# A change to a kernel

A Trainium2 kernel in raw Bass. Each change is traced through the code before it is run; then its result is given, and at the end why.

## The inputs

From the reference program:

~~~python
D_MODEL = 1024
BATCH = 1
SEQ = 256
DEPTH = 1
MEM_TOKENS = 256
EPS = 1e-6
MLA_HEADS = 8
MLA_NOPE = 64
MLA_ROPE = 32
MLA_V = 64
MLA_Q_RANK = 256
MLA_KV_RANK = 128
ROPE_BASE = 10000.0
Q_BLOCK = 128
HY_WIDTH = D_MODEL - MLA_HEADS * MLA_V
HY_ORDER = 2
HY_DIRS = 2
HY_BANDS = 16
HY_EMB = 1 + 2 * HY_BANDS
HY_FFN = 64
HY_TARGET = 1e-2
HY_FAST_PCT = 0.3
HY_SLOW_PCT = 1.5
OFF_Q = 0
OFF_KV = OFF_Q + MLA_Q_RANK
OFF_KR = OFF_KV + MLA_KV_RANK
OFF_HY = OFF_KR + MLA_ROPE
IN_COLS = OFF_HY + 3 * HY_WIDTH
MEM_HEADS = 4
MEM_HEAD_DIM = D_MODEL // MEM_HEADS
N_GROUPS = 4
EXPERTS_PER_GROUP = 8
TOP_K_IN_GROUP = 2
D_EXPERT = 256
D_MIX = D_MODEL
D_LRU = D_MIX // 2
D_ATTN = D_MIX - D_LRU
N_LRU_BLOCKS = 8
LRU_BLOCK = D_LRU // N_LRU_BLOCKS
CONV_WIDTH = 4
LRU_C = 8.0
N_HEADS = 8
HEAD_DIM = D_ATTN // N_HEADS
MOBA_BLOCK = 256
MOBA_TOPK = 3
Q_CHUNK = 32
REL_BUCKETS = 32
REL_MAX_DIST = 128
N_EXPERTS = N_GROUPS * EXPERTS_PER_GROUP
EXPERT_TOPK = 2
MOE_ROWS = 128
N_MOD = 6
def setup_inputs(seed=0):
    out = dict(first_inputs(seed))
    for name, value in second_inputs(seed + 1).items():
        if name != "x":
            out[name + "_2"] = value
    return out
def setup_inputs(seed=0):
    import zlib
    import numpy as np
    out = dict(_drawn_inputs(seed))
    spreads = {}
    factors = {'q_norm_g': 2.975,
     'hy_freq': 5.737,
     'attn_out_g': 3.166,
     'hy_out_g': 2.954,
     'cross_norm_g': 8.0,
     'mem_norm_g': 5.685,
     'ffn_norm_g': 3.702,
     'b_route_group': 7.656,
     'b_route_expert': 4.25,
     'final_norm_g': 20.798,
     'b_ada_2': 3.617,
     'conv_b_2': 8.0,
     'w_gate_a_2': 3.259,
     'b_gate_a_2': 64.0,
     'b_gate_x_2': 23.312,
     'rel_bias_2': 2.814,
     'norm_lru_g_2': 94.589,
     'norm_attn_g_2': 79.118,
     'ln1_b_2': 2.69,
     'b_router_group_2': 38.42,
     'b_router_expert_2': 60.756,
     'ln2_b_2': 2.76}
    for name, (base, spread) in spreads.items():
        noise = np.random.default_rng([zlib.crc32(name.encode()), seed]).standard_normal(out[name].shape)
        drawn = base * np.exp(spread * noise) if base else spread * noise
        out[name] = __import__('jax').numpy.asarray(drawn.astype(out[name].dtype))
    for name, factor in factors.items():
        out[name] = (out[name] * factor).astype(out[name].dtype)
    return out
~~~

## The kernel

This version passes the check below. Parts that the changes do not touch are left out, as marked.

~~~python
from contextlib import ExitStack
import concourse.bass as bass
import numpy as np
from concourse import mybir
F32 = mybir.dt.float32
F32R = mybir.dt.float32r
I32 = mybir.dt.int32
ALU = mybir.AluOpType
ACT = mybir.ActivationFunctionType
AXX = mybir.AxisListType.X
P = 128
S = 256
D = 1024
KD = D // P
TT = S // P
H1, NOPE, ROPE, VD = 8, 64, 32, 64
# ... lines 17 to 21 left out
XH, XHD = 4, 256
# ... lines 23 to 25 left out
NPAIR = 2 * S
WIN = 64
SORTED = NPAIR + WIN
# ... lines 29 to 59 left out
def _tables():
# ... lines 61 to 85 left out
    scale = (NOPE + ROPE) ** -0.5
# ... lines 87 to 89 left out
    th = 2 * np.pi * tt * ff / (2 * S)
# ... lines 91 to 117 left out
UNITS = [("filt", 2048 + 2048 + 512 + 256 + 256 + 64 + 64), ("lat", KD * LAT), ("hy0", KD * HW), ("hy1", KD * HW), ("hy2", KD * HW),
         ("mla", 2 * H1 * P + H1 * NOPE + H1 * VD)] \
    + [(f"ada{i}", 4096) for i in range(6)] \
# ... lines 121 to 127 stand in the diff
GU = 2 * KD * FE
FEAT = S + 2 * FFN
STAGES = [("f1", 1), ("f2", 1), ("f3_0", 4), ("hT", 4), ("sp0", 5), ("f3_1", 4), ("lat", 2), ("sp1", 5),
# ... lines 131 to 133 left out
for _h in range(H1):
# ... lines 135 to 142 left out
for _h in range(XH):
    STAGES += ([(f"ada{6 + _h}", 1)] if _h < 2 else []) + [(f"xT{_h}", 1)] \
        + ([(f"adac{6 + _h}", 1)] if _h < 2 else []) + ([(f"xs{_h + 2}", 1)] if _h + 2 < XH else []) + [(f"xv{_h}", 1)]
STAGES += [("mo", 4)]
def _moe_stages(b):
    ada = [[(f"ada{i}", 1), (f"adac{i}", 1)] if b == 1 else [] for i in (8, 9)]
    return [(f"rT{b}", 4), (f"rt{b}", 1)] + ada[0] + [(f"cnt{b}", 1)] + ada[1] + [("bias", 1)] * (b == 1) + [(f"gx{b}", 8), (f"swT{b}", 2)] \
        + [("g2r", 2)] * (b == 2) + [(f"yTa{b}", 4), (f"sct{b}", 4), (f"yTb{b}", 4)]
# ... lines 151 to 162 stand in the diff
for _name, _w, *_at in STAGES:
    for _j in range(_w):
# ... lines 165 to 169 left out
for _s, _st in (("mk", "mk"), ("mv", "mv"), ("wo", "wo"), ("mq", "mq"), ("mo", "mo")):
    LAST.update({f"{_s}0": (_st, 1), f"{_s}1": (_st, 3)})
LAST.update({f"ada{_i}": (f"adac{_i}", 0) for _i in range(12)})
# ... lines 173 to 185 stand in the diff
    n = 0
    for name, w in order:
        if name == tag:
            return n + (w if t is None else t + 1)
        n += w
    raise KeyError(tag)
def two_blocks(nc, A, out):
    ctx = ExitStack()
    with ctx:
        def sb(name, shape, dt=F32):
            return ctx.enter_context(nc.sbuf_tensor(name, shape, dt))
        made = {}
        def sem(name):
            if name not in made:
                made[name] = ctx.enter_context(nc.semaphore(name))
            return made[name]
        tab = sb("tab", [P, NTAB])
# ... lines 203 to 209 stand in the diff
        biasr, zero32 = [keep[:, 0:36], keep[:, 36:72]], keep[:, 72:104]
        mod = sb("mod", [P, 48])
        cm = sb("cm", [P, KD, 32])
# ... lines 213 to 226 left out
        HT = three(HTf[:, :], KD)
        XN = three(XNf[:, :], TT)
# ... lines 229 to 231 left out
            return col[0:rows, COL_AT[name] + k:COL_AT[name] + k + w]
        ident, ones, stack = T("ident"), T("ones"), T("stack")
# ... lines 234 to 240 stand in the diff
            return arena[:, at:at + n]
        dft = area(0, 2048)
# ... lines 243 to 268 left out
        low_x, low_m = three(XNf[:, :], KD), three(area(12288, 2048), KD)
# ... lines 270 to 280 left out
        xn_high = three(area(KD * SORTED + NPAIR, 2048), TT)
        xn_low = three(area(KD * SORTED + NPAIR + 2048, 2048), TT)
        ytok_low = three(area(at + 1536, NPAIR // P * D), NPAIR // P)
        diag2, g2row = three(HTf[:, 0:1024], KD), HTf[:, 1024:2048]
# ... lines 285 to 291 left out
        xc, rg, ig, aa, th, hh, gy, sq = [three(area(3072 + 1024 * i, 1024), 4) for i in range(8)]
        diag1 = three(area(10240, 1024), KD)
# ... lines 294 to 296 left out
        score = area(15872, 384)
# ... lines 298 to 302 left out
        def take(pe, stage, j=0):
            b, use = place(stage, j)
            assert use == taken[b], (stage, j, taken)
            taken[b] += 1
            if use:
                pe.wait_ge(sem(f"bank_free{b}"), use)
            return bank[b]
        def full(last, stage, j=0):
            last.then_inc(sem(f"bank_full{place(stage, j)[0]}"), 1)
        def got(eng, stage, j=0):
            b, use = place(stage, j)
            eng.wait_ge(sem(f"bank_full{b}"), use + 1)
            return bank[b]
        def free(last, stage, j=0):
            last.then_inc(sem(f"bank_free{place(stage, j)[0]}"), 1)
        def ready(eng, stage, j=0):
            b, use = place(stage, j)
            eng.wait_ge(sem(f"bank_free{b}"), use + 1)
# ... lines 321 to 342 left out
        def R(ap):
            return bass.AP(rounded[ap.tensor.name], ap.offset, ap.ap)
# ... lines 345 to 351 left out
        def high(act, name, chunks):
            arrived(act, name)
            for c in chunks:
                if c >= 2:
                    if name in ("wp0", "wp1") and c == 3:
                        got(act, f"wpa{name[2]}", 1)
                    else:
                        act.wait_ge(sem("w_used"), 2 * SPLIT.index(name) + c - 1 - (name == "wp1"))
                w, h = part_at(name, c)
                nc.scalar.activation(R(h), w, ACT.Copy).then_inc(sem("w_high"), 1)
        def low(dve, name, chunks):
            for c in chunks:
                dve.wait_ge(sem("w_high"), chunks_to(name, c))
                w, h = part_at(name, c)
                nc.vector.tensor_tensor(R(w), w, R(h), ALU.subtract).then_inc(sem("w_low"), 1)
# ... lines 367 to 375 left out
        nmax, rsum, rinv = three(stat(16), H1), three(stat(16), H1), three(stat(16), H1)
        xmax, xsum, xinv = three(stat(8), XH), three(stat(8), XH), three(stat(8), XH)
        amax, asum, ainv = three(stat(16), H1), three(stat(16), H1), three(stat(16), H1)
        bn_ = [[stat(12) for _ in range(TT)] for _ in range(4)]
        mv_ = [three(stat(4), TT) for _ in range(4)]
# ... lines 381 to 386 stand in the diff
        L = three(route(72), TT)
        gmx, gex, gsum, pgrp = route(2), three(route(8), TT), route(2), route(2)
# ... lines 389 to 453 left out
        def _(pe):
# ... lines 455 to 458 left out
                    pe.wait_ge(sem("normed"), upto(NORMS, ready_sem, t))
# ... lines 460 to 464 left out
            def banks_of(stage):
                return [(stage, j) for j in range(4)]
# ... lines 467 to 499 left out
            def channel_chunk(stage, u, name, c, ps, x, x_low, src):
                ready(pe, *src[c])
                pe.wait_ge(sem("w_low"), chunks_to(name, c))
                wl, wh = part_at(name, c)
                for a in range(2):
                    k = 2 * c + a
                    for i in range(4):
                        o = slice(i * P, (i + 1) * P)
                        last = three_pass(ps[i // 2][:, (i % 2) * S:(i % 2 + 1) * S],
                                          ((wh[:, a, o], wl[:, a, o]), (x[:, k, :], x_low[:, k, :])),
                                          k == 0 and i % 2 == 0, k == KD - 1 and i % 2 == 1)
                        if k == KD - 1 and i % 2:
                            full(last, stage, 2 * u + i // 2)
                if c < 2:
                    last.then_inc(sem("w_used"), 1)
# ... lines 515 to 677 left out
                        pe.wait_ge(sem("normed"), upto(NORMS, "ao_n" if j < 2 else "z_n", t))
# ... lines 679 to 740 left out
                pe.wait_ge(sem("xn_low"), TT * b)
# ... lines 742 to 878 left out
            def gate_row(stage, dg, ready_sem):
                pe.wait_ge(sem(ready_sem), 1)
                for j in range(2):
                    ps = take(pe, stage, j)
                    full(mm(ps[:, :], ones, dg[:, 4 * j:4 * j + 4, :].rearrange("p a b -> p (a b)"),
                            start=True, stop=True), stage, j)
# ... lines 885 to 909 left out
            def first_scores(c):
                if c == 1:
                    all_ready("aq", 2)
# ... lines 913 to 918 stand in the diff
                    wp_ps[u] = [take(pe, f"wpa{u}", t) for t in range(TT)]
                pe.wait_ge(sem("w_low"), chunks_to(f"wp{u}", c))
                wl, wh = part_at(f"wp{u}", c)
                for a in range(2):
                    i = 2 * c + a
                    for t in range(TT):
                        tok = slice(t * P, (t + 1) * P)
                        last = three_pass(wp_ps[u][t][:, :], ((loT[:, i, tok], lo_low[:, i, tok]), (wh[:, a, :], wl[:, a, :])),
                                          i == 0, i == 3)
                        if i == 3:
                            full(last, f"wpa{u}", t)
                if c == 0:
                    last.then_inc(sem("w_used"), 1)
# ... lines 932 to 943 left out
            def token_sums(stage, src):
                ps = take(pe, stage)
                for t in range(TT):
# ... lines 947 to 969 stand in the diff
                for c in range(3):
                    last = tr(ps[:, c * P:(c + 1) * P], prob2[:, h % 2, c * P:(c + 1) * P], ident)
                full(last, f"aT{h}")
                if h + 2 < H1:
# ... lines 974 to 984 left out
                if h % 2:
# ... lines 986 to 992 stand in the diff
            token_sums("ass", th)
# ... lines 994 to 998 left out
        def _(act):
            A_ = nc.scalar.activation
            steps = [0]
            def link(ins):
                steps[0] += 1
                ins.then_inc(sem("act_step"), 1)
                act.wait_ge(sem("act_step"), steps[0])
            squared = [0]
            def square(junk_, src, total):
# ... lines 1008 to 1010 left out
                A_(junk_, src, ACT.Square, accum_out=total).then_inc(sem("squares"), 1)
# ... lines 1012 to 1029 left out
            A_(mod[:, 0:8], C("c_2", 0, 8), ACT.Silu).then_inc(sem("silu_c"), 1)
# ... lines 1031 to 1042 left out
            def hyena_conv(third):
                if third:
                    got(act, f"hyT{third - 1}", 1)
                for j in range(2):
                    ps = got(act, f"hy{third}", j)
                    for a in range(2):
                        i = 4 * third + 2 * j + a
                        A_(conv_t[:, 2 * j + a, :], ps[:, a * S:(a + 1) * S], ACT.Identity,
                           scale=C("hy_conv_w", 12 + i), bias=C("hy_conv_b", i)).then_inc(sem("mid_tap"), 1)
# ... lines 1052 to 1060 left out
            def high_evac(stage, dst, n, scale, bias=None):
                for j in range(n):
                    ps = got(act, stage, j)
                    for a in range(2):
                        k = 2 * j + a
                        src = ps[:, a * S:(a + 1) * S]
                        if scale is None:
                            last = A_(R(dst[:, k, :]), src, ACT.Copy)
                        elif bias is None:
                            last = A_(R(dst[:, k, :]), src, ACT.Copy, scale=scale(k))
                        else:
                            last = A_(R(dst[:, k, :]), src, ACT.Identity, scale=scale(k), bias=bias(k))
                    last.then_inc(sem("x_high"), 1)
# ... lines 1074 to 1117 left out
            for h in range(H1):
# ... lines 1119 to 1124 left out
                for t in range(TT):
                    last = A_(prob[:, h % 2, t, :], ps[:, t * S:(t + 1) * S], ACT.Exp, bias=nmax[:, h, t:t + 1],
                              accum_out=rsum[:, h, t:t + 1])
# ... lines 1128 to 1166 left out
                A_(R(oT[:, 2 * h:2 * h + 2, :]), three(ps[:, :], 2), ACT.Copy).then_inc(sem("x_high"), 1)
            for h in range(XH):
# ... lines 1169 to 1172 left out
                for t in range(TT):
                    last = A_(prob[:, h % 2, t, :], ps[:, t * S:(t + 1) * S], ACT.Exp, bias=xmax[:, h, t:t + 1],
                              scale=float(XHD ** -0.5), accum_out=xsum[:, h, t:t + 1])
# ... lines 1176 to 1193 left out
            def moe(b):
# ... lines 1195 to 1202 left out
                    A_(R(xn_high[:, t, :]), XN[:, t, :], ACT.Copy).then_inc(sem("xn_high"), 1)
# ... lines 1204 to 1222 left out
                for j in range(2):
                    ps = got(act, f"swT{b}", j)
                    for a in range(2):
                        last = A_(spare[:, 2 * j + a, :], ps[:, a * S:(a + 1) * S], ACT.Copy,
                                  accum_out=pair_w[:, 2 * j + a:2 * j + a + 1])
                    last.then_inc(sem("x_high"), 1)
# ... lines 1229 to 1259 left out
                with act.If(n > 0):
                    with act.Fori(0, n) as j:
                        act.wait_ge(sem(f"extra_gu{b}"), j + 1)
                        A_(gu_sb, gu_bank[:, :], ACT.Copy).then_inc(sem(f"extra_gs{b}"), 1)
# ... lines 1264 to 1266 left out
                        A_(d_sb[:, 0:512], d_bank[0][:, :], ACT.Copy).then_inc(sem(f"extra_d{b}"), 1)
                if b == 1:
                    link(A_(dev_f, ones[:, 0:TT], ACT.Sqrt))
                for j in range(8):
                    ps = got(act, (f"yTa{b}", f"yTb{b}")[j // 4], j % 4)
                    A_(R(ytok[:, j // 2, (j % 2) * 512:(j % 2 + 1) * 512]), ps[:, :], ACT.Copy,
                       scale=pair_w[:, j // 2:j // 2 + 1]).then_inc(sem("x_high"), 1)
            moe(1)
            def deviation(t):
                act.wait_ge(sem("moments"), t + 1)
                ready(act, "sct1", 2 * t + 1)
                A_(dev_u[:, t:t + 1], mv_[0][:, t, 1:2], ACT.Sqrt, bias=eps_f[:, t:t + 1]).then_inc(sem("dev"), 1)
# ... lines 1279 to 1287 left out
            A_(dev_f, eps_f, ACT.Sqrt, scale=float(1 / (EPS2 * ALPHA ** 2))).then_inc(sem("dev"), 1)
            act.wait_ge(sem("bias_out"), 16)
            for o, nk in ((0, S), (S, P)):
# ... lines 1291 to 1297 stand in the diff
            high(act, "win2", (0, 1))
            for j in range(2):
                ps = got(act, "xl", j)
                for a in range(2):
                    i = 2 * j + a
                    A_(xc[:, i, :], ps[:, a * S:(a + 1) * S], ACT.Identity, scale=C("conv_w_2", 12 + i),
                       bias=C("conv_b_2", i)).then_inc(sem("last_tap"), 1)
# ... lines 1305 to 1316 left out
            for i in range(4):
                A_(th[:, i, :], rg[:, i, :], ACT.Tanh, scale=sp8[:, i:i + 1])
            high(act, "win3", (3,))
# ... lines 1320 to 1329 stand in the diff
                    got(act, f"aT{h - 2}")
                A_(prob2[:, h % 2, 0:P], score[:, 0:P], ACT.Exp, bias=amax[:, h, 0:1],
                   accum_out=asum[:, h, 0:1]).then_inc(sem("a_prob"), 1)
                A_(prob2[:, h % 2, P:P + S], score[:, P:P + S], ACT.Exp, bias=amax[:, h, 1:2],
                   accum_out=asum[:, h, 1:2]).then_inc(sem("a_prob"), 1)
            def attention_out(i):
                ps = got(act, f"ap{i}")
                if i == 0:
                    act.wait_ge(sem("lru_in"), 1)
# ... lines 1339 to 1381 stand in the diff
        def _(dve):
            V = nc.vector
            steps = [0]
            def link(ins):
                steps[0] += 1
                ins.then_inc(sem("dve_step"), 1)
                dve.wait_ge(sem("dve_step"), steps[0])
# ... lines 1389 to 1392 left out
            def normalised(tag, src, dst, rstd, done):
                dve.wait_ge(sem("roots"), upto(ROOTS, tag))
                for t in range(TT):
                    V.tensor_scalar(dst(t), src(t), rstd[:, t:t + 1], None, ALU.mult).then_inc(sem("normed"), 1)
                norm_done(done)
            def moments_of(i, t):
                link(V.bn_stats(bn_[i][t][:, 0:6], X[:, t, 0:512]))
                link(V.bn_stats(bn_[i][t][:, 6:12], X[:, t, 512:1024]))
                V.bn_aggr(mv_[i][:, t, :], bn_[i][t][:, :].rearrange("p (a b) -> p a b", a=2)).then_inc(sem("moments"), 1)
            def moments(i):
# ... lines 1403 to 1417 left out
            x_highs = [0]
            def low_evac(stage, hi, dst, n, scale, bias=None, early=True):
# ... lines 1420 to 1424 left out
                    dve.wait_ge(sem("x_high"), x_highs[0])
# ... lines 1426 to 1528 left out
            dve.wait_ge(sem("roots"), upto(ROOTS, "lkv"))
# ... lines 1530 to 1634 left out
            def x_out(h):
                ps = got(dve, f"xv{h}")
                x_highs[0] += 1
                dve.wait_ge(sem("x_high"), x_highs[0])
# ... lines 1639 to 1664 left out
            def moe(b):
                if b == 1:
                    normalised("r", lambda t: X[:, t, :], lambda t: XN[:, t, :], rstd_r, "xn_r1")
                    gain, shift = (lambda k: C("ffn_norm_g", k)), None
# ... lines 1669 to 1674 stand in the diff
                lg = three(ps[:, 0:128], TT)[:, :, 0:G + NE]
                free(V.tensor_tensor(L, lg, biasr[b - 1].unsqueeze(1).broadcast_to([P, TT, G + NE]), ALU.add), f"rt{b}")
# ... lines 1677 to 1693 left out
                V.tensor_tensor(m2, i2, m1, ALU.subtract).then_inc(sem("e_diff"), 1)
# ... lines 1695 to 1727 left out
                if b == 1:
                    modulation(9)
# ... lines 1730 to 1735 stand in the diff
                        last = V.tensor_scalar(xsT[:, k, 0:NPAIR], ps[:, :], gain(k), None, ALU.mult)
# ... lines 1737 to 1739 left out
                for j in range(2):
                    ps = got(dve, f"swT{b}", j)
                    x_highs[0] += 1
                    dve.wait_ge(sem("x_high"), x_highs[0])
# ... lines 1744 to 1854 left out
                for j in range(8):
# ... lines 1856 to 1858 left out
                    dve.wait_ge(sem("x_high"), x_highs[0])
# ... lines 1860 to 1864 left out
            def gained(j):
                ps = got(dve, "sct1", j)
                if j % 2 == 0:
                    dve.wait_ge(sem("squares"), upto(SQUARES, "f", j))
                cols = slice((j % 2) * 512, (j % 2 + 1) * 512)
                V.tensor_tensor(X[:, j // 2, cols], ps[:, :], ROW[:, cols], ALU.mult).then_inc(sem("f_gain"), 1)
            def gained_moments(t):
                dve.wait_ge(sem("f_gain"), 2 * t + 2)
                moments_of(0, t)
                dve.wait_ge(sem("squares"), upto(SQUARES, "f", 2 * t + 1))
# ... lines 1875 to 1879 left out
            def block2_start(t):
                dve.wait_ge(sem("dev"), t + 1)
                link(V.reciprocal(rstd_n[0][:, t:t + 1], dev_u[:, t:t + 1]))
                V.tensor_scalar(XN[:, t, :], X[:, t, :], mv_[0][:, t, 0:1], rstd_n[0][:, t:t + 1],
                                ALU.subtract, ALU.mult).then_inc(sem("normed"), 1)
# ... lines 1885 to 1892 left out
            block2_start(1)
# ... lines 1894 to 1902 stand in the diff
            dve.wait_ge(sem("dev"), TT + 1)
            V.reciprocal(scale_f, dev_f)
            low(dve, "win0", (2, 3))
            low(dve, "win2", (0, 1))
# ... lines 1907 to 1927 left out
            low(dve, "win3", (2, 3))
            dve.wait_ge(sem("decay"), 1)
            for j in range(2):
# ... lines 1931 to 1941 stand in the diff
                return bass.AP(ap.tensor, ap.offset + step * (n - 1), [*ap.ap[:-1], [-step, n]])
            def a_max(h):
                ps = got(dve, f"as{h}")
                if h >= 1:
                    dve.wait_ge(sem("a_prob"), TT * h)
# ... lines 1947 to 1955 stand in the diff
                for t, cols in enumerate((slice(0, P), slice(P, P + S))):
                    p = prob2[:, h % 2, cols]
                    V.tensor_scalar(p, p, ainv[:, h, t:t + 1], None, ALU.mult).then_inc(sem("a_norm"), 1)
            def attention_low(i):
                ps = got(dve, f"ap{i}")
                x_highs[0] += 1
                dve.wait_ge(sem("x_high"), x_highs[0])
# ... lines 1963 to 1965 left out
            def wp_lru(u):
                cols = slice(u * 512, (u + 1) * 512)
                for t in range(TT):
                    ps = got(dve, f"wpa{u}", t)
                    link(V.scalar_tensor_tensor(out=mix[t], in0=ps[:, :], scalar=rstd_a[:, 2 + t:3 + t],
                                                in1=g1row[:, cols], op0=ALU.mult, op1=ALU.mult))
                    x = X[:, t, cols]
                    free(V.scalar_tensor_tensor(out=x, in0=x, scalar=scale_f[:, t:t + 1], in1=mix[t], op0=ALU.mult, op1=ALU.add),
                         f"wpa{u}", t)
                for t in range(TT):
                    ready(dve, f"wpa{u}", t)
            def wp_attention(t):
                for u in range(2):
# ... lines 1979 to 1982 left out
                    free(V.tensor_tensor(X[:, t, cols], X[:, t, cols], mix[u], ALU.add), f"wpb{t}", u)
# ... lines 1984 to 1999 stand in the diff
                    dve.wait_ge(sem("a_even"), h // 2)
# ... lines 2001 to 2063 stand in the diff
                    before(t)
                    moments_of(i, t)
                    dve.wait_ge(sem("rows"), rows)
                    dve.wait_ge(sem("moments"), MOMENTS.index((i, t)) + 1)
                    link(V.scalar_tensor_tensor(out=X[:, t, :], in0=X[:, t, :], scalar=mv_[i][:, t, 0:1],
                                                in1=ROW[:, 0:1024], op0=ALU.subtract, op1=ALU.mult))
                dve.wait_ge(sem("roots"), upto(ROOTS, f"ln{i}"))
# ... lines 2071 to 2090 left out
        def _(pool):
            G_ = nc.gpsimd
            steps = [0]
            def link(ins):
                steps[0] += 1
                ins.then_inc(sem("pool_step"), 1)
                pool.wait_ge(sem("pool_step"), steps[0])
            order = []
            def rooted(tag):
                order.append(tag)
                assert tuple(order) == tuple(n for n, _ in ROOTS[:len(order)])
                pool.wait_ge(sem("roots"), len(order))
            def root(waits, sums, out_, width, eps, done):
                for s in waits:
                    pool.wait_ge(sem("squares"), upto(SQUARES, s))
                link(G_.tensor_scalar(out_, sums, 1.0 / width, eps, ALU.mult, ALU.add))
                G_.tensor_tensor(out_, out_, half_neg[:, 0:out_.shape[1]], ALU.pow).then_inc(sem("roots"), 1)
                rooted(done)
# ... lines 2109 to 2113 left out
            G_.memset(h2[64:65, :], 1.0).then_inc(sem("h2_one"), 1)
            pool.wait_ge(sem("h2_one"), 1)
            for n, m in enumerate((krb[:, :, :], cm[:, :, :], zero32)):
                G_.memset(m, 0.0).then_inc(sem("zeros"), 1)
# ... lines 2118 to 2127 left out
            for n in range(ORDER):
# ... lines 2129 to 2134 left out
                for t in range(TT):
                    G_.tensor_tensor(skip_z[:, t, :], Z[:, t, :], skip[:, n, :], ALU.mult).then_inc(sem("skip_z"), 1)
                    pool.wait_ge(sem("skip_z"), TT * n + t + 1)
            root(["ao"], ssq_o[:, 0:2], rstd_o[:, 0:2], HW, EPS1, "ao")
            root(["m"], ssq_m, rstd_m, D, EPS1, "m")
            root(["z"], ssq_o[:, 2:4], rstd_o[:, 2:4], HW, EPS1, "z")
            root(["c"], ssq_c, rstd_c, D, EPS1, "c")
            for j in range(2):
# ... lines 2143 to 2155 stand in the diff
            G_.memset(relb[BUCKETS:BUCKETS + 1, :], NEG).then_inc(sem("mask_row"), 1)
            pool.wait_ge(sem("mask_row"), 1)
            pool.wait_ge(sem("moments"), TT)
# ... lines 2159 to 2161 left out
            broadcast_row(ROW[:, 0:1024], "ln1_g_2", D, "rows")
            broadcast_row(ROW[:, 1024:2048], "ln1_b_2", D, "rows")
# ... lines 2164 to 2181 stand in the diff
                pool.dma_start(out[t * P:(t + 1) * P, :], X[:, t, :]).then_inc(sem("stored"), 16)
            pool.wait_ge(sem("stored"), 16 * TT)
# ... lines 2184 to 2257 left out
~~~

## The check

Each version is built for the chip and then run in the instruction-level simulator with its race detector on. The run must end, and the outputs must be finite and agree with the reference within bounds. A version can fail by a data race, a semaphore race, a deadlock, NaN or inf, wrong values, a read of memory that it has not written, or a refusal by the build. The simulator fills memory that was never written with NaN and refuses most reads of bytes that still belong to an earlier tile.

## Change 1, to the kernel above

~~~diff
--- before.py
+++ after.py
@@ -121,7 +121,7 @@
     + [(n, 4096) for n in ("mk0", "mk1", "mv0", "mv1", "wo0", "wo1", "mq0", "mq1", "ada6", "ada7", "mo0", "mo1",
                            "ada8", "ada9")]
 UNITS1 = len(UNITS)
-UNITS2 = [(n, 4096) for n in ("win0", "ada10", "ada11", "win2", "win3", "win4", "win1", "wp0", "wp1")]
+UNITS2 = [(n, 4096) for n in ("win0", "ada10", "ada11", "win2", "win3", "win1", "win4", "wp0", "wp1")]
 PLACE = {n: i for i, (n, _) in enumerate(UNITS)}
 MOE_AT = [UNITS1, UNITS1 + NE + len(UNITS2)]
 PLACE.update({n: UNITS1 + NE + i for i, (n, _) in enumerate(UNITS2)})
@@ -151,12 +151,11 @@
 STAGES += _moe_stages(1)
 STAGES += [("ada10", 1), ("ada11", 1)]
 STAGES += [("uT", 4), ("xl", 2), ("adac10", 1), ("adac11", 1), ("aq", 2), ("ga", 2), ("gx", 2), ("ak", 2)]
-STAGES += [("av", 2, (6, 7)), ("as0", 1, (0,)), ("as1", 1, (1,))]
+STAGES += [("yl", 2, (6, 7)), ("av", 2, (4, 5)), ("as0", 1, (0,)), ("as1", 1, (1,))]
 for _h in range(H1):
     STAGES += [(f"aT{_h}", 1, (2,))] + ([(f"as{_h + 2}", 1, (_h % 2,))] if _h + 2 < H1 else [])
-    STAGES += {0: [("yl", 2, (6, 7))], 4: [("g1r", 2, (6, 7))], 5: [("wpa0", 2, (6, 7))],
-               6: [("lss", 1, (4,))], 7: [("wpa1", 2, (4, 5))]}.get(_h, [])
-    STAGES += [(f"ap{_h // 2}", 1, (3,))] if _h % 2 == 0 else []
+    STAGES += {2: [("g1r", 2, (6, 7))], 4: [("wpa0", 2, (6, 7))], 6: [("lss", 1, (0,)), ("wpa1", 2, (4, 5))]}.get(_h, [])
+    STAGES += [(f"ap{_h // 2}", 1, ((3, 4, 5, 3)[_h // 2],))] if _h % 2 == 0 else []
 STAGES += [("wpb0", 2, (0, 1)), ("ass", 1, (3,)), ("wpb1", 2, (2, 6))]
 STAGES += _moe_stages(2)
 PLACE_AT, _n, _used = {}, 0, [0] * 8
@@ -173,13 +172,14 @@
 LAST.update({f"win{_i}": (_st, 1) for _i, _st in enumerate(("xl", "yl", "aq", "ak", "av"))})
 LAST.update({"wp0": ("wpb1", 0), "wp1": ("wpb1", 1)})
 SPLIT = ["lat", "hy0", "hy1", "hy2", "mk0", "mk1", "mv0", "mv1", "wo0", "wo1", "mq0", "mq1", "mo0", "mo1",
-         "win0", "win2", "win3", "win4", "win1", "wp0", "wp1"]
+         "win0", "win2", "win3", "win1", "win4", "wp0", "wp1"]
 CHUNKS = KD // 2
-PARTS = [(_s, _c) for _s in SPLIT[:-2] for _c in range(CHUNKS)] \
+PARTS = [(_s, _c) for _s in SPLIT[:-4] for _c in range(CHUNKS)] \
+    + [("win1", 0), ("win1", 1), *(("win4", _c) for _c in range(CHUNKS)), ("win1", 2), ("win1", 3)] \
     + [(_s, _c) for _c0 in (0, 2) for _s in ("wp0", "wp1") for _c in (_c0, _c0 + 1)]
 SQUARES = [("x", 2), ("l", 4), ("ao", 2), ("m", 2), ("z", 2), ("c", 2), ("r", 2), ("f", 4)]
 ROOTS = [(_t, 1) for _t in ("x", "lq", "lkv", "ao", "m", "z", "c", "r", "lru", "ln3")]
-MOMENTS = [(0, 0), (0, 1), (1, 0), (2, 0), (1, 1), (2, 1), (3, 0), (3, 1)]
+MOMENTS = [(0, 0), (0, 1), (1, 0), (1, 1), (2, 1), (3, 0), (3, 1)]
 DEVS = [(0, 0), (0, 1), "f", "a", (1, 0), (2, 0), (1, 1), (2, 1)]
 NORMS = [(_t, 2) for _t in ("xn_x", "ao_n", "xn_m", "z_n", "xn_c", "xn_r1", "xn_u", "xn_r2")]
 def upto(order, tag, t=None):
@@ -203,7 +203,7 @@
         col = sb("col", [P, NCOL])
         X = sb("X", [P, TT, D])
         ROW = sb("ROW", [P, TT * D])
-        st = sb("st", [P, 344])
+        st = sb("st", [P, 352])
         tabi = sb("tabi", [1, 64], I32)
         wr = sb("wr", [P, 2, KD * (G + NE)])
         keep = sb("keep", [P, 2 * (G + NE) + NE])
@@ -234,7 +234,7 @@
         used = {"st": 0, "route": 0}
         def stat(n):
             used["st"] += n
-            assert used["st"] <= 344
+            assert used["st"] <= 352
             return st[:, used["st"] - n:used["st"]]
         def area(at, n):
             assert at + n <= AR
@@ -381,6 +381,7 @@
         rstd_n = [stat(2) for _ in range(4)]
         ssq_a, rstd_a, dev_a, eps_a, eps_2, idle = [stat(n) for n in (4, 4, 2, 2, 1, 1)]
         dev_n = [None, stat(2), stat(2)]
+        sum_z, mean_z, ssq_z = stat(1), stat(1), stat(1)
         sp_l, sp8 = stat(28), stat(4)
         sp8n = stat(4)
         half_neg = stat(4)
@@ -913,6 +914,9 @@
                     all_ready("ak", 2)
                     a_scores(0)
                     a_scores(1)
+            yl_ps = [take(pe, "yl", i) for i in range(2)]
+            for c in range(2):
+                channel_chunk("yl", 0, "win1", c, yl_ps, HT, low_x, banks_of("uT"))
             token_out("av", ["win4"], HT, low_x, banks_of("uT"), between=first_scores)
             def wp_lru(u, c):
                 if c == 0:
@@ -947,23 +951,23 @@
                     for i in range(4):
                         last = mm(ps[:, t:t + 1], src[:, i, t * P:(t + 1) * P], ones[:, 0:1], start=i == 0, stop=i == 3)
                 full(last, stage)
-            wp_ps, yl_ps = {}, []
+            wp_ps = {}
             def beside(h):
-                if h < CHUNKS:
-                    if h == 0:
-                        yl_ps.extend(take(pe, "yl", i) for i in range(2))
-                    channel_chunk("yl", 0, "win1", h, yl_ps, HT, low_x, banks_of("uT"))
+                if h < 2:
+                    channel_chunk("yl", 0, "win1", 2 + h, yl_ps, HT, low_x, banks_of("uT"))
+                elif h == 2:
+                    gate_row("g1r", diag1, "diag1")
                 elif h == 4:
-                    gate_row("g1r", diag1, "diag1")
-                elif h == 5:
                     pe.wait_ge(sem("lo_low"), 1)
                     wp_lru(0, 0)
+                elif h == 5:
+                    wp_lru(0, 1)
                 elif h == 6:
-                    wp_lru(0, 1)
                     pe.wait_ge(sem("squared"), 6)
                     token_sums("lss", sq)
-                else:
                     wp_lru(1, 0)
+                elif h == 7:
+                    wp_lru(1, 1)
             for h in range(H1):
                 pe.wait_ge(sem("a_norm"), TT * (h + 1))
                 ps = take(pe, f"aT{h}")
@@ -986,7 +990,6 @@
                     full(last, f"ap{h // 2}")
                 else:
                     last.then_inc(sem("a_even"), 1)
-            wp_lru(1, 1)
             wp_attention(0, 0)
             pe.wait_ge(sem("squared"), 8)
             ready(pe, "ap3")
@@ -1291,7 +1294,14 @@
                 act.dma_start(BT[:, :, o:o + nk], bass.AP(bias_rows.tensor, P, [[1, P], [2 * S, H1], [1, nk]])
                               ).then_inc(sem("bias_in"), 16)
             act.wait_ge(sem("mod"), 1)
-            high_evac("uT", HT, 4, lambda k: mod[:, 8 + k:9 + k], lambda k: mod[:, k:k + 1])
+            for j in range(4):
+                ps = got(act, "uT", j)
+                for a in range(2):
+                    k = 2 * j + a
+                    src = ps[:, a * S:(a + 1) * S]
+                    A_(low_x[:, k, :], src, ACT.Identity, scale=mod[:, 8 + k:9 + k], bias=mod[:, k:k + 1])
+                    last = A_(R(HT[:, k, :]), src, ACT.Identity, scale=mod[:, 8 + k:9 + k], bias=mod[:, k:k + 1])
+                last.then_inc(sem("x_high"), 1)
             ada_evac(10)
             ada_evac(11)
             high(act, "win0", (2, 3))
@@ -1320,10 +1330,10 @@
             for i in range(4):
                 last = A_(aa[:, i, :], rg[:, i, :], ACT.Exp, scale=sp8n[:, i:i + 1])
             last.then_inc(sem("decay"), 1)
-            high(act, "win4", (0, 1))
+            high(act, "win1", (0, 1))
             act.wait_ge(sem("mult2"), 1)
             A_(th[:, :, :], th[:, :, :], ACT.Sqrt).then_inc(sem("mult"), 1)
-            high(act, "win4", (2, 3))
+            high(act, "win4", (0, 1, 2))
             def a_exp(h):
                 act.wait_ge(sem("a_max"), h + 1)
                 if h >= 2:
@@ -1339,43 +1349,54 @@
                 A_(th[:, i, :], ps[:, 0:S], ACT.Square).then_inc(sem("squared"), 1)
                 A_(R(aoT[:, i, :]), ps[:, 0:S], ACT.Copy, scale=C("norm_attn_g_2", i)).then_inc(sem("x_high"), 1)
             a_exp(0)
-            high(act, "win1", (0, 1))
+            high(act, "win4", (3,))
             a_exp(1)
+            high(act, "win1", (2, 3))
             copies("av", [V2[:, t, :] for t in range(TT)])
             for h in range(H1):
                 if h + 2 < H1:
                     a_exp(h + 2)
-                if h in (1, 2):
-                    high(act, "win1", (h + 1,))
-                if h == 3:
-                    high(act, "wp0", (0, 1))
-                if h in (2, 4, 6):
-                    attention_out(h // 2 - 1)
-                if h == 4:
+                if h == 2:
                     for j in range(2):
                         ps = got(act, "yl", j)
                         free(A_(gy[:, 2 * j:2 * j + 2, :], three(ps[:, :], 2), ACT.Gelu_apprx_tanh), "yl", j)
-                    high(act, "wp1", (0, 1))
+                if h in (2, 4, 6):
+                    attention_out(h // 2 - 1)
+                if h == 2:
+                    high(act, "wp0", (0, 1))
+                if h == 3:
                     copies("g1r", [g1row[:, 0:512], g1row[:, 512:1024]])
                     act.wait_ge(sem("lru_out"), 1)
                     for i in range(4):
                         A_(R(loT[:, i, :]), hh[:, i, :], ACT.Copy, scale=C("norm_lru_g_2", i)).then_inc(sem("lo_g"), 1)
                     for i in range(4):
                         A_(sq[:, i, :], hh[:, i, :], ACT.Square).then_inc(sem("squared"), 1)
+                if h == 4:
+                    high(act, "wp1", (0, 1))
+                if h == 5:
+                    high(act, "wp0", (2,))
                 if h == 6:
-                    high(act, "wp0", (2,))
-                if h == 7:
                     high(act, "wp0", (3,))
                     act.wait_ge(sem("zeros"), 1)
                     link(A_(idle, eps_2, ACT.Sqrt))
+                if h == 7:
+                    high(act, "wp1", (2,))
             attention_out(3)
-            high(act, "wp1", (2, 3))
+            high(act, "wp1", (3,))
             ready(act, "ass")
             A_(dev_a, eps_a, ACT.Sqrt).then_inc(sem("dev"), 1)
-            for t in range(TT):
-                for i in (1, 2):
-                    act.wait_ge(sem("moments"), MOMENTS.index((i, t)) + 1)
-                    A_(dev_n[i][:, t:t + 1], mv_[i][:, t, 1:2], ACT.Sqrt, bias=eps_2).then_inc(sem("dev"), 1)
+            def deviation_of(i, t):
+                act.wait_ge(sem("moments"), MOMENTS.index((i, t)) + 1)
+                A_(dev_n[i][:, t:t + 1], mv_[i][:, t, 1:2], ACT.Sqrt, bias=eps_2).then_inc(sem("dev"), 1)
+            junk2 = area(14336, 1024)
+            deviation_of(1, 0)
+            act.wait_ge(sem("x_mid"), 1)
+            link(A_(junk2, X[:, 0, :], ACT.Copy, accum_out=sum_z))
+            link(A_(mean_z, sum_z, ACT.Copy, scale=-1.0 / D))
+            link(A_(junk2, X[:, 0, :], ACT.Square, bias=mean_z, accum_out=ssq_z))
+            A_(dev_n[2][:, 0:1], ssq_z, ACT.Sqrt, scale=1.0 / D, bias=eps_2).then_inc(sem("dev"), 1)
+            deviation_of(1, 1)
+            deviation_of(2, 1)
             link(A_(idle, eps_2, ACT.Exp))
             moe(2)
         @block.vector
@@ -1669,6 +1690,10 @@
                 else:
                     gain, shift = (lambda k: mod[:, 32 + k:33 + k]), (lambda k: mod[:, 24 + k:25 + k])
                 channel_evac(f"rT{b}", HT, 4, gain, shift)
+                for t in range(TT):
+                    dve.wait_ge(sem("xn_high"), TT * (b - 1) + t + 1)
+                    V.tensor_tensor(R(xn_low[:, t, :]), XN[:, t, :], R(xn_high[:, t, :]), ALU.subtract
+                                    ).then_inc(sem("xn_low"), 1)
                 ps = got(dve, f"rt{b}")
                 dve.wait_ge(sem("bias_r"), 32)
                 dve.wait_ge(sem("zeros"), 3)
@@ -1730,6 +1755,9 @@
                     ready(dve, "adac9")
                     link(V.tensor_scalar(mod[:, 8:16], mod[:, 8:16], 1.0, None, ALU.add))
                     V.tensor_scalar(mod[:, 32:40], mod[:, 32:40], 1.0, None, ALU.add).then_inc(sem("mod"), 1)
+                if b == 2:
+                    V.tensor_tensor(diag2, ident.unsqueeze(1).broadcast_to([P, KD, P]),
+                                    mod[:, 40:48].unsqueeze(2).broadcast_to([P, KD, P]), ALU.mult).then_inc(sem("diag2"), 1)
                 for k in range(1, KD, 2):
                     ps = got(dve, f"gx{b}", k)
                     if shift is None:
@@ -1894,9 +1922,13 @@
             norm_done("xn_u")
             low(dve, "win0", (0,))
             idb = ident.unsqueeze(1).broadcast_to([P, KD, P])
-            for js in ((0,), (1, 2, 3)):
-                low_evac("uT", HT, low_x, js, lambda k: mod[:, 8 + k:9 + k], lambda k: mod[:, k:k + 1])
-                if js == (0,):
+            for j in range(4):
+                x_highs[0] += 1
+                dve.wait_ge(sem("x_high"), x_highs[0])
+                for k in (2 * j, 2 * j + 1):
+                    last = V.tensor_tensor(R(low_x[:, k, :]), low_x[:, k, :], R(HT[:, k, :]), ALU.subtract)
+                free(last, "uT", j)
+                if j == 0:
                     low(dve, "win0", (1,))
             V.tensor_tensor(diag1, idb, mod[:, 16:24].unsqueeze(2).broadcast_to([P, KD, P]), ALU.mult
                             ).then_inc(sem("diag1"), 1)
@@ -1931,11 +1963,17 @@
                 ready(dve, "gx", j)
             link(V.tensor_tensor(hh, aa, aa, ALU.mult))
             V.scalar_tensor_tensor(out=th, in0=hh, scalar=1.0, in1=th, op0=ALU.add, op1=ALU.mult).then_inc(sem("mult2"), 1)
-            low(dve, "win4", (0, 1))
+            low(dve, "win1", (0, 1))
             channel_evac("ak", K2, 2, None, even=0)
             channel_evac("ak", K2, 2, None, even=1)
             link(V.tensor_tensor(ig, ig, xc, ALU.mult))
-            low(dve, "win4", (2, 3))
+            low(dve, "win4", (0, 1))
+            dve.wait_ge(sem("mult"), 1)
+            V.tensor_tensor(ig, ig, th, ALU.mult).then_inc(sem("lru_in"), 1)
+            dve.wait_ge(sem("lru_in"), 1)
+            for i in range(4):
+                V.tensor_tensor_scan(hh[:, i, :], aa[:, i, :], ig[:, i, :], 0.0, ALU.mult, ALU.add).then_inc(sem("scanned"), 1)
+            low(dve, "win4", (2,))
             dve.wait_ge(sem("bias_in"), 32)
             def backwards(ap):
                 step, n = ap.ap[-1]
@@ -1947,9 +1985,9 @@
                 free(V.scalar_tensor_tensor(out=score, in0=ps[:, 0:P + S], scalar=0.125, in1=backwards(BT[:, h, :]),
                                             op0=ALU.mult, op1=ALU.add), f"as{h}")
                 ready(dve, f"as{h}")
-                link(V.reduce_max(amax[:, h, 0:1], score[:, 0:P], AXX))
-                link(V.reduce_max(amax[:, h, 1:2], score[:, P:P + S], AXX))
-                V.tensor_scalar(amax[:, h, :], amax[:, h, :], -1.0, None, ALU.mult).then_inc(sem("a_max"), 1)
+                V.tensor_reduce(out=amax[:, h, 0:1], in_=score[:, 0:P], axis=AXX, op=ALU.max, negate=True)
+                V.tensor_reduce(out=amax[:, h, 1:2], in_=score[:, P:P + S], axis=AXX, op=ALU.max, negate=True
+                                ).then_inc(sem("a_max"), 1)
             def a_norm(h):
                 dve.wait_ge(sem("a_prob"), TT * (h + 1))
                 link(V.reciprocal(ainv[:, h, :], asum[:, h, :]))
@@ -1984,16 +2022,11 @@
                 for u in range(2):
                     ready(dve, f"wpb{t}", u)
             a_max(0)
-            low(dve, "win1", (0,))
+            low(dve, "win4", (3,))
             a_norm(0)
             a_max(1)
-            low(dve, "win1", (1,))
-            dve.wait_ge(sem("mult"), 1)
-            V.tensor_tensor(ig, ig, th, ALU.mult).then_inc(sem("lru_in"), 1)
-            dve.wait_ge(sem("lru_in"), 1)
+            low(dve, "win1", (2, 3))
             a_norm(1)
-            for i in range(4):
-                V.tensor_tensor_scan(hh[:, i, :], aa[:, i, :], ig[:, i, :], 0.0, ALU.mult, ALU.add).then_inc(sem("scanned"), 1)
             for h in range(H1):
                 ps = got(dve, f"aT{h}")
                 if h >= 2 and h % 2 == 0:
@@ -2001,63 +2034,66 @@
                 elif h >= 2:
                     got(dve, f"ap{h // 2 - 1}")
                 free(V.tensor_copy(probT2[:, h % 2, :], ps[:, 0:3 * P]), f"aT{h}")
+                if 1 <= h and h + 1 < H1:
+                    a_norm(h + 1)
                 if h + 2 < H1:
                     a_max(h + 2)
-                if h in (1, 2):
-                    low(dve, "win1", (h + 1,))
                 if h in (2, 4, 6):
                     attention_low(h // 2 - 1)
+                if h == 2:
+                    for j in range(2):
+                        ready(dve, "yl", j)
+                    dve.wait_ge(sem("scanned"), 4)
+                    V.tensor_tensor(hh, hh, gy, ALU.mult).then_inc(sem("lru_out"), 1)
                 if h == 3:
                     low(dve, "wp0", (0, 1))
-                if 1 <= h and h + 1 < H1:
-                    a_norm(h + 1)
-                if h == 4:
-                    dve.wait_ge(sem("scanned"), 4)
-                    for j in range(2):
-                        ready(dve, "yl", j)
-                    V.tensor_tensor(hh, hh, gy, ALU.mult).then_inc(sem("lru_out"), 1)
-                    low(dve, "wp1", (0, 1))
                     dve.wait_ge(sem("lo_g"), 4)
                     for i in range(4):
                         last = V.scalar_tensor_tensor(out=R(lo_low[:, i, :]), in0=hh[:, i, :], scalar=C("norm_lru_g_2", i),
                                                       in1=R(loT[:, i, :]), op0=ALU.mult, op1=ALU.subtract)
                     last.then_inc(sem("lo_low"), 1)
+                if h == 4:
+                    low(dve, "wp1", (0, 1))
+                if h == 5:
+                    low(dve, "wp0", (2,))
                 if h == 6:
-                    low(dve, "wp0", (2,))
+                    low(dve, "wp0", (3,))
                 if h == 7:
-                    low(dve, "wp0", (3,))
                     ps = got(dve, "lss")
                     free(V.tensor_copy(ssq_a[:, 2:4], ps[:, 0:2]), "lss")
+                    low(dve, "wp1", (2,))
+                    dve.wait_ge(sem("roots"), upto(ROOTS, "lru"))
+                    wp_lru(0)
             attention_low(3)
-            low(dve, "wp1", (2, 3))
-            dve.wait_ge(sem("roots"), upto(ROOTS, "lru"))
-            wp_lru(0)
+            low(dve, "wp1", (3,))
             ps = got(dve, "ass")
             free(V.tensor_scalar(eps_a, ps[:, 0:TT], 1.0 / HW, EPS2, ALU.mult, ALU.add), "ass")
             wp_lru(1)
             dve.wait_ge(sem("dev"), DEVS.index("a") + 1)
             link(V.reciprocal(rstd_a[:, 0:2], dev_a))
-            def mid_norms(t):
-                def root(i):
-                    dve.wait_ge(sem("dev"), DEVS.index((i, t)) + 1)
-                    link(V.reciprocal(rstd_n[i][:, t:t + 1], dev_n[i][:, t:t + 1]))
+            def root(i, t):
+                dve.wait_ge(sem("dev"), DEVS.index((i, t)) + 1)
+                link(V.reciprocal(rstd_n[i][:, t:t + 1], dev_n[i][:, t:t + 1]))
+            def mid_norm(t):
                 moments_of(1, t)
                 dve.wait_ge(sem("rows"), 48)
                 dve.wait_ge(sem("moments"), MOMENTS.index((1, t)) + 1)
                 link(V.scalar_tensor_tensor(out=X[:, t, :], in0=X[:, t, :], scalar=mv_[1][:, t, 0:1],
                                             in1=ROW[:, 0:1024], op0=ALU.subtract, op1=ALU.mult))
-                root(1)
+                root(1, t)
                 V.scalar_tensor_tensor(out=X[:, t, :], in0=X[:, t, :], scalar=rstd_n[1][:, t:t + 1],
                                        in1=ROW[:, 1024:2048], op0=ALU.mult, op1=ALU.add).then_inc(sem("x_mid"), 1)
                 dve.wait_ge(sem("x_mid"), t + 1)
-                moments_of(2, t)
-                root(2)
-                dve.wait_ge(sem("moments"), MOMENTS.index((2, t)) + 1)
-                V.tensor_scalar(XN[:, t, :], X[:, t, :], mv_[2][:, t, 0:1], rstd_n[2][:, t:t + 1],
-                                ALU.subtract, ALU.mult).then_inc(sem("normed"), 1)
             for t in range(TT):
                 wp_attention(t)
-                mid_norms(t)
+                mid_norm(t)
+            root(2, 0)
+            V.tensor_scalar(XN[:, 0, :], X[:, 0, :], mean_z, rstd_n[2][:, 0:1], ALU.add, ALU.mult).then_inc(sem("normed"), 1)
+            moments_of(2, 1)
+            root(2, 1)
+            dve.wait_ge(sem("moments"), MOMENTS.index((2, 1)) + 1)
+            V.tensor_scalar(XN[:, 1, :], X[:, 1, :], mv_[2][:, 1, 0:1], rstd_n[2][:, 1:2],
+                            ALU.subtract, ALU.mult).then_inc(sem("normed"), 1)
             norm_done("xn_r2")
             def full_layer_norm(i, rows, done, before=lambda t: None):
                 for t in range(TT):
@@ -2143,13 +2179,6 @@
                 ready(pool, "mixT", j)
             broadcast_row(ROW[:, 0:1024], "final_norm_g", D, "rows")
             root(["r"], ssq_r, rstd_r, D, EPS1, "r")
-            def low_tokens(b):
-                for t in range(TT):
-                    pool.wait_ge(sem("xn_high"), TT * (b - 1) + t + 1)
-                    G_.tensor_tensor(R(xn_low[:, t, :]), XN[:, t, :], R(xn_high[:, t, :]), ALU.subtract
-                                     ).then_inc(sem("xn_low"), 1)
-                    pool.wait_ge(sem("xn_low"), TT * (b - 1) + t + 1)
-            low_tokens(1)
             got(pool, "rt1")
             pool.dma_start(oneh, A["onehot"]).then_inc(sem("onehot"), 16)
             pool.dma_start(relb[0:BUCKETS, :], A["rel_bias_2"]).then_inc(sem("onehot"), 16)
@@ -2164,18 +2193,13 @@
             ready(pool, "lss")
             root([], ssq_a[:, 2:4], rstd_a[:, 2:4], HW, EPS2, "lru")
             def ln_root(i):
-                pool.wait_ge(sem("moments"), TT * (i + 1))
+                pool.wait_ge(sem("moments"), MOMENTS.index((i, TT - 1)) + 1)
                 link(G_.tensor_scalar(rstd_n[i], mv_[i][:, :, 1], EPS2, 1.0, ALU.add, ALU.mult))
                 G_.tensor_tensor(rstd_n[i], rstd_n[i], half_neg[:, 0:2], ALU.pow).then_inc(sem("roots"), 1)
                 rooted(f"ln{i}")
             pool.wait_ge(sem("x_mid"), TT)
             broadcast_row(ROW[:, 0:1024], "ln2_g_2", D, "rows")
             broadcast_row(ROW[:, 1024:2048], "ln2_b_2", D, "rows")
-            low_tokens(2)
-            got(pool, "rt2")
-            G_.tensor_tensor(diag2, ident.unsqueeze(1).broadcast_to([P, KD, P]),
-                             mod[:, 40:48].unsqueeze(2).broadcast_to([P, KD, P]), ALU.mult).then_inc(sem("diag2"), 1)
-            pool.wait_ge(sem("diag2"), 1)
             ln_root(3)
             for t in range(TT):
                 pool.wait_ge(sem("x_end"), t + 1)
~~~

### Trace

1. The diff in order:
 - UNITS2, SPLIT and PARTS put win1 before win4, with the parts interleaved.
 - STAGES: yl on banks 6,7, av on 4,5, lss on 0, ap on 3,4,5,3. g1r, wpa0 and wpa1 come earlier.
 - MOMENTS loses (2,0). `st` grows to 352 and gains sum_z, mean_z and ssq_z.
 - PE: yl chunks 0,1 before av; `beside` is reshuffled.
 - ACT: uT writes fp32 to low_x as well as HT; high() is reordered; the (2,0) deviation is computed with junk2.
 - DVE: xn_low and diag2 come from Pool. uT low becomes an in-place subtract. The scan is earlier, a_max has no links, and wp_lru(0) is earlier.
 - Pool: low_tokens and the diag2 write are removed.

2. Do the split counts agree with the issue orders? PARTS after win3 is win1 0,1; win4 0-3; win1 2,3; wp0 0,1; wp1 0,1; wp0 2,3; wp1 2,3. ACT issues win1 (0,1), win4 (0,1,2), win4 (3), win1 (2,3), wp0 (0,1) at h=2, wp1 (0,1) at h=4, wp0 2 at h=5, wp0 3 at h=6, wp1 2 at h=7, then wp1 3. DVE issues low() in the same sequence. They agree.

3. w_used: SPLIT indices are win1 17, win4 18, wp0 19, wp1 20. PE increments to 35,36 (yl c=0,1), then 37,38 (av c=0,1), 39 (wp_lru(0,0)) and 40 (wp_lru(1,0)). The waits are win4 c=2: 37, c=3: 38; win1 c=2: 35, c=3: 36; wp0 c=2: 39; wp1 c=2: 42-1-1=40. wp0 c=3 and wp1 c=3 use `got(act, f"wpa{name[2]}", 1)`, filled at PE h=5 and h=7. All match. `part_at` is left out; every reuse of a chunk c-2 of one name is covered by these waits. wp0's high follows the yl evacuation and wp1's follows the av copies.

4. Banks, by order of take. Bank 6,7: yl, g1r (h=2), wpa0 (h=4), wpb1 on 6. Bank 4,5: av, ap1 on 4 (h=2), ap2 on 5 (h=4), wpa1 (h=6). Bank 0: as0,2,4,6, lss (h=6), wpb0. Bank 3: ap0, ap3, ass. PE code takes them in that order, so the `taken` assert holds. wpa1 needs ap2 freed by attention_low(2) at DVE h=6, which needs nothing from wpa1.

5. Deadlock around h=2? ACT: a_exp(4) needs a_max(4), issued by DVE in its h=2 after a_norm(3). a_norm(3) needs a_exp(3) from ACT h=1. ACT then takes yl, full at PE `beside(1)`, which needs low win1 3; DVE did that before the loop. DVE then waits x_high from attention_out(0), `ready` yl, scanned 4, and gives lru_out. ACT h=3 takes g1r, full at PE h=2 after yl was freed, then waits lru_out. DVE h=3 waits lo_g 4, then gives lo_low; PE h=4 waits it. No cycle.

6. Before the loop: DVE low win1 (0,1) follows ACT high win1 (0,1), which precedes the mult2 wait. PE yl 0,1 and av 0 run. ACT high win4 2 waits 37, fed by DVE low win4 0. DVE waits mult, which ACT gives before win4. a_max(0) comes after low win4 2, and low win4 3 needs 38 from av chunk 1. av's scores need the aq and ak evacuations, which DVE issued earlier. This drains.

7. End: PE lss waits squared 6. ACT gives 1 at h=2, 4 at h=3, and attention_out(1) makes 6 at h=4, after every sq write. ass waits 8, the total of 4+4. DVE h=7: lss, low wp1 2 (ACT high at 40 from PE h=6), roots for "lru", wp_lru(0) with wpa0 full at h=5. Closed. The storage of `mix` is left out, so its overlap with attention buffers at this earlier point cannot be settled.

8. uT: does ACT overwrite XN that PE still transposes? low_x is `three(XNf[:, :], KD)`; k=0,1 are columns 0-511, which are token half 0, channel blocks 0-3. Bank 0 full only covers blocks 0,1 if channels are the outer loop. The visible `pe.wait_ge(sem("normed"), upto(NORMS, ready_sem, t))` sits directly one loop deep with t, so t is outer. When bank 0 becomes full at t=1, all t=0 reads are done; k=0..3 are safe. k=4,5 are columns 1024-1535, blocks 0-3 of t=1, read by j=0,1, and are written after j=2 is full. k=6,7 wait j=3. Safe.

9. The uT handoff: DVE waits x_high per j, incremented by the last ACT write of that j, then subtracts R(HT) in place from fp32 low_x and frees the bank. ACT's PSUM reads precede x_high, so the free covers both. x_high counts stay at four per side.

10. a_max: two `tensor_reduce` with negate, only the second increments. They write different columns and both read score, which `ready(dve, f"as{h}")` settled. VectorE is strict FIFO in the Trainium skill's PSUM and TensorE pages, so the second's completion covers the first. Negated max equals the former value.

11. Scan: `ig*xc` is linked; mult is waited; lru_in self-waited; then scan writes hh. attention_out(0) still waits lru_in before writing th. gy is written after yl is full, and lru_out waits scanned 4 and yl freed. sq aliases diag1 at 10240; sq is written after g1r is full. Ordered.

12. Block 2 norm: MOMENTS gives (1,0)=3, (1,1)=4, (2,1)=5, (3,1)=7, and DVE issues them so. DEVS (1,0),(2,0),(1,1),(2,1) matches ACT. x_mid 1 orders X[:,0,:] before ACT reads it. mean_z is -sum/D, linked before Square takes it as bias; ssq_z/D + eps is the variance form; XN adds mean_z. Values are right. The DVE read of mean_z follows the dev wait. junk2 is 14336-15359, below score at 15872. Its other tenants are left out; wpb0 was full before, so attention reads have ended.

13. xn_low on DVE waits xn_high TT*(b-1)+t+1; PE still waits TT*b. ACT's xn_high needs only normed as far as printed. For b=2 region 7168-9215 holds th and hh, whose last readers, ass and wpa, finished before wpb1 was evacuated.

14. diag2 is HTf 0-1023, which aliases HT read by the rt2 matmuls. DVE has passed `got(dve, f"rt{b}")` before writing it, replacing Pool's `got(pool, "rt2")`. ln_root(3) waits moments 7. Pool's rt1 wait stays.

15. No fault follows from the printed lines. The riskiest new access is ACT's write to low_x over XN, closed by the t-outer transposes and `got(act, "uT", j)`. The unseen placements of junk2's other tenants and of `mix` are the residue. The forecast is that the version passes.

Verdict before the run: it passes the check (chance of passing: 77 in 100).

### Result

The version passed the check. It also gave the right result on a Trainium2 chip.

## Why change 1 passed

A near version deadlocked:

~~~text
DeadlockException: Deadlock detected!
simulate(): machine quiescent with 9 timeline(s) still parked — deadlock:
  The program has branches, so an instruction said to be still to come may never run.
  Core 0: PL is stuck at I-8099 (TensorScalarPtr, kernel.py:2197): moments (Sem225) is 7 and must be >= 8. Everything found on this core that adds to it has run; DVE I-7993 (BNStatsAggregate, kernel.py:1422) is the last in program order.
  Core 0: PE is stuck at I-8116 (EventSemaphore, just after kernel.py:869): barrier_Pool_Activation_PE_DVE_SP_release (Sem97) is 0 and must be >= 1. PL I-8123 (EventSemaphore) would add 4, but comes 8 instructions after I-8099, where PL is stuck.
[cut]
~~~

From that version to this one:

~~~diff
--- before.py
+++ after.py
@@ -2194,5 +2194,5 @@
             root([], ssq_a[:, 2:4], rstd_a[:, 2:4], HW, EPS2, "lru")
             def ln_root(i):
-                pool.wait_ge(sem("moments"), TT * (i + 1))
+                pool.wait_ge(sem("moments"), MOMENTS.index((i, TT - 1)) + 1)
                 link(G_.tensor_scalar(rstd_n[i], mv_[i][:, :, 1], EPS2, 1.0, ALU.add, ALU.mult))
                 G_.tensor_tensor(rstd_n[i], rstd_n[i], half_neg[:, 0:2], ALU.pow).then_inc(sem("roots"), 1)
~~~

The easiest place to break is a count. The change takes tile 0's second mid norm away from `moments_of(2, t)`. ACT now forms it from `sum_z`, `mean_z` and `ssq_z`, so `(2, 0)` leaves `MOMENTS` and DVE raises `moments` one time fewer.

The list now has 7 entries, and DVE issues `bn_aggr` in the same order. Pool's last wait must follow: `pool.wait_ge(sem("moments"), MOMENTS.index((i, TT - 1)) + 1)` gives 7 for `i` = 3, since `(3, 1)` has index 6.

The near version kept `TT * (i + 1)` = 2 * 4 = 8. Its message states the result: Pool is stuck because `moments` "is 7 and must be >= 8", everything that adds to it has run, and DVE I-7993 is the last. PE's parked barrier is downstream: the Pool instruction that would add to it comes after the stuck one. Before the change there were 8 entries, so 8 was right.

The deciding rule comes from the code and the message: a wait threshold may not exceed the increments issued.

The replacement is also ordered. ACT waits `x_mid` 1 before reading `X[:, 0, :]`, links sum, mean and square, and then raises `dev`. DVE waits `DEVS.index((2, 0)) + 1` before using the root and `mean_z`.

The trace in hindsight. The forecast was right. Step 12 recounted `MOMENTS`, and step 14 decided the case: "ln_root(3) waits moments 7". The trace reached the new value but did not show that the old formula would have asked for 8.

Step 13 is false in part: "th and hh, whose last readers, ass and wpa". The wpa matmuls read `loT` and `lo_low`; the last readers of `hh` are the ACT Square writes to `sq` and the DVE write of `lo_low`. Both finish earlier, so the ordering stands.

Step 8's token-outer order rests on a partly printed loop. Steps 7 and 12 left `mix` and the other tenants of `junk2` open; the pass shows no conflict in the simulated run.

To carry over. When a change removes one producer's increments from a shared counting semaphore, recompute every wait on it, on other engines too, above all thresholds written as formulas such as `TT * (i + 1)` and not looked up in the order list.
